# Pre-summing part of the second-column w_down blocks during the attention loop, through a third pass over the staging buffers

A Trainium2 kernel in raw Bass, reviewed for correctness before it was run.

## The reference

~~~python
import jax, jax.numpy as jnp
from jax import lax
import numpy as np
D_MODEL = 2048
BATCH = 1
SEQ = 512
DEPTH = 1
CHUNK = 64
N_MIXERS = 2
HEAD_DIM = 128
N_HEADS = D_MODEL // HEAD_DIM
Q_BLOCK = 128
POOL_WINDOWS = (2, 4, 8, 16)
N_POOL_GROUPS = len(POOL_WINDOWS)
POOL_GROUP = D_MODEL // N_POOL_GROUPS
D_FF = -(-8 * D_MODEL // (3 * 256)) * 256
N_FOX_LAYERS = (DEPTH + N_MIXERS - 1) // N_MIXERS
N_POOL_LAYERS = DEPTH // N_MIXERS
RMS_EPS = 1e-6
NEG_INF = -1e30
kernel_name = "fox_pool_hybrid_encoder"
def rmsnorm(x, g):
    xf = x.astype(jnp.float32)
    y = xf * lax.rsqrt(jnp.mean(xf * xf, axis=-1, keepdims=True) + RMS_EPS)
    return (y * g.astype(jnp.float32)).astype(x.dtype)
def forgetting_attention(h, w_in, b_f, g_q, g_k, w_out):
    B, S, D = h.shape
    proj = jnp.einsum('bsd,de->bse', h, w_in)
    q = proj[..., :D].reshape(B, S, N_HEADS, HEAD_DIM)
    k = proj[..., D:2 * D].reshape(B, S, N_HEADS, HEAD_DIM)
    v = proj[..., 2 * D:3 * D].reshape(B, S, N_HEADS, HEAD_DIM)
    f_logit = proj[..., 3 * D:]
    q = rmsnorm(q, g_q)
    k = rmsnorm(k, g_k)
    log_f = jax.nn.log_sigmoid((f_logit + b_f).astype(jnp.float32))
    c = jnp.cumsum(log_f, axis=1).transpose(0, 2, 1)
    nb = S // Q_BLOCK
    q_blocks = q.reshape(B, nb, Q_BLOCK, N_HEADS, HEAD_DIM).transpose(1, 0, 2, 3, 4)
    c_blocks = c.reshape(B, N_HEADS, nb, Q_BLOCK).transpose(2, 0, 1, 3)
    starts = jnp.arange(nb) * Q_BLOCK
    k_pos = jnp.arange(S)
    scale = HEAD_DIM ** -0.5
    def block(args):
        qb, cb, start = args
        s = jnp.einsum('bqhd,bkhd->bhqk', qb, k).astype(jnp.float32) * scale
        s = s + (cb[..., :, None] - c[..., None, :])
        q_pos = start + jnp.arange(Q_BLOCK)
        s = jnp.where(q_pos[:, None] >= k_pos[None, :], s, NEG_INF)
        p = jax.nn.softmax(s, axis=-1).astype(v.dtype)
        return jnp.einsum('bhqk,bkhd->bqhd', p, v)
    o = lax.map(block, (q_blocks, c_blocks, starts))
    o = o.transpose(1, 0, 2, 3, 4).reshape(B, S, D)
    return jnp.einsum('bsd,de->bse', o, w_out)
def multiscale_pool(h, w, b, scale):
    B, S, D = h.shape
    hf = h.astype(jnp.float32)
    cs = jnp.concatenate([jnp.zeros((B, 1, D), jnp.float32), jnp.cumsum(hf, axis=1)], axis=1)
    t = jnp.arange(S)
    means = []
    for g, win in enumerate(POOL_WINDOWS):
        csg = cs[..., g * POOL_GROUP:(g + 1) * POOL_GROUP]
        lo = jnp.maximum(t + 1 - win, 0)
        cnt = (t + 1 - lo).astype(jnp.float32)
        means.append((csg[:, t + 1] - csg[:, lo]) / cnt[None, :, None])
    y = (jnp.concatenate(means, axis=-1) - hf).astype(h.dtype)
    y = jnp.einsum('bsgc,gce->bsge', y.reshape(B, S, N_POOL_GROUPS, POOL_GROUP), w).reshape(B, S, D)
    return (y + b) * scale
def swiglu(h, w_gu, w_down):
    gu = jnp.einsum('bsd,df->bsf', h, w_gu)
    gate, up = gu[..., :D_FF], gu[..., D_FF:]
    return jnp.einsum('bsf,fd->bsd', jax.nn.silu(gate) * up, w_down)
def setup_inputs(seed: int = 0) -> dict:
    key = jax.random.key(seed)
    ks = jax.random.split(key, 13)
    f32 = jnp.float32
    D = D_MODEL
    x = jax.random.normal(ks[0], (BATCH, SEQ, D), f32)
    mix_norm_g = 1.0 + 0.02 * jax.random.normal(ks[1], (DEPTH, D), f32)
    ffn_norm_g = 1.0 + 0.02 * jax.random.normal(ks[2], (DEPTH, D), f32)
    fox_w_in = jax.random.normal(ks[3], (N_FOX_LAYERS, D, 3 * D + N_HEADS), f32) * D ** -0.5
    fox_b_f = 2.0 + 0.5 * jax.random.normal(ks[4], (N_FOX_LAYERS, N_HEADS), f32)
    fox_q_norm_g = 1.0 + 0.02 * jax.random.normal(ks[5], (N_FOX_LAYERS, HEAD_DIM), f32)
    fox_k_norm_g = 1.0 + 0.02 * jax.random.normal(ks[6], (N_FOX_LAYERS, HEAD_DIM), f32)
    fox_w_out = jax.random.normal(ks[7], (N_FOX_LAYERS, D, D), f32) * D ** -0.5
    pool_w = jax.random.normal(ks[8], (N_POOL_LAYERS, N_POOL_GROUPS, POOL_GROUP, POOL_GROUP), f32) * POOL_GROUP ** -0.5
    pool_b = 0.01 * jax.random.normal(ks[9], (N_POOL_LAYERS, D), f32)
    pool_scale = 1.0 + 0.02 * jax.random.normal(ks[10], (N_POOL_LAYERS, D), f32)
    ffn_w_gate_up = jax.random.normal(ks[11], (DEPTH, D, 2 * D_FF), f32) * D ** -0.5
    ffn_w_down = jax.random.normal(ks[12], (DEPTH, D_FF, D), f32) * D_FF ** -0.5
    return {"x": x, "mix_norm_g": mix_norm_g, "ffn_norm_g": ffn_norm_g,
            "fox_w_in": fox_w_in, "fox_b_f": fox_b_f, "fox_q_norm_g": fox_q_norm_g,
            "fox_k_norm_g": fox_k_norm_g, "fox_w_out": fox_w_out,
            "pool_w": pool_w, "pool_b": pool_b, "pool_scale": pool_scale,
            "ffn_w_gate_up": ffn_w_gate_up, "ffn_w_down": ffn_w_down}
def reference(x, mix_norm_g, ffn_norm_g, fox_w_in, fox_b_f, fox_q_norm_g, fox_k_norm_g,
              fox_w_out, pool_w, pool_b, pool_scale, ffn_w_gate_up, ffn_w_down):
    for i in range(DEPTH):
        j = i // N_MIXERS
        h = rmsnorm(x, mix_norm_g[i])
        if i % N_MIXERS == 0:
            x = x + forgetting_attention(h, fox_w_in[j], fox_b_f[j], fox_q_norm_g[j],
                                         fox_k_norm_g[j], fox_w_out[j])
        else:
            x = x + multiscale_pool(h, pool_w[j], pool_b[j], pool_scale[j])
        h = rmsnorm(x, ffn_norm_g[i])
        x = x + swiglu(h, ffn_w_gate_up[i], ffn_w_down[i])
    return x
_drawn_inputs = setup_inputs
def setup_inputs(seed=0):
    import zlib
    import numpy as np
    out = dict(_drawn_inputs(seed))
    spreads = {}
    factors = {'mix_norm_g': 4.2, 'ffn_norm_g': 4.006, 'fox_q_norm_g': 7.391, 'fox_k_norm_g': 8.0}
    for name, (base, spread) in spreads.items():
        noise = np.random.default_rng([zlib.crc32(name.encode()), seed]).standard_normal(out[name].shape)
        drawn = base * np.exp(spread * noise) if base else spread * noise
        out[name] = __import__('jax').numpy.asarray(drawn.astype(out[name].dtype))
    for name, factor in factors.items():
        out[name] = (out[name] * factor).astype(out[name].dtype)
    return out
~~~

## The kernel before

This version passed the check below.

Parts that the change does not touch are left out, as marked.

~~~python
from contextlib import ExitStack
import numpy as np
import concourse.bass as bass
from concourse import mybir
P = 128
F32 = mybir.dt.float32
F32R = mybir.dt.float32r
ALU = mybir.AluOpType
ACT = mybir.ActivationFunctionType
AX = mybir.AxisListType
EPS = 1e-6
NEG_INF = -1e30
BIG = 3.0e38
def encoder_layer(nc, x, mix_g, ffn_g, w_in, b_f, g_q, g_k, w_out, w_gu, w_down, y):
    S, D = x.shape
    NH = b_f.shape[1]
    HD = g_q.shape[1]
    FF = w_down.shape[0]
    NT = S // P
    KU = 4
    KG = D // (KU * P)
    NK = D // P
    CW = 512
    HW = S // 2
    ND = D // CW
    NP = FF // CW
    QKV = 3 * HD
    assert NT == 4 and KG == 4 and ND == 4 and HD == P and S == CW and NH == 16 and FF % CW == 0
    U_OUT = KG * NH
    U_FFN = U_OUT + KG * ND
    B_OUT, B_FFN = 4 * NH, 4 * NH + 4 * ND
    OFF = [0, 128, 384, 768]
    SW = 1280
    NSTEP = FF // (2 * P)
    BLOCKS = [8, 7, 7]
    FIRST = [0, 8, 15]
    R_DOWN = NP
    NR = NP + 2 * len(BLOCKS)
    ROUND_K = [8] * NP + [k for k in BLOCKS for _ in range(2)]
    BASE = [sum(2 * k for k in ROUND_K[:r]) for r in range(NR + 1)]
    UNITS = [(r, g, j) for r in range(NR) for g in range(2) for j in range(ROUND_K[r])]
    NU = len(UNITS)
    LANDED, HI_COUNT, T_COUNT = [], [], []
    in_slot, his, ts = [0] * 4, 0, 0
    for n, (r_, g_, j_) in enumerate(UNITS):
        in_slot[n % 4] += 32
        LANDED.append(in_slot[n % 4])
        T_COUNT.append(ts)
        his += 1 + g_
        ts += g_ and (r_ < R_DOWN or (r_ - R_DOWN) % 2 == 1)
        HI_COUNT.append(his)
    A11, A12, S4, S2, S1, S3, A22, A21 = range(8)
    dram_c = nc.dram_tensor("c_scratch", (NH, S), F32, kind="Internal").ap()
    dram_forms = nc.dram_tensor("forms_scratch", (NSTEP, P, 7, HW), F32, kind="Internal").ap()
    PRE_FIRST, PRE_END = 2, 2 + FF // CW
    dram_t = nc.dram_tensor("t_scratch", (PRE_END, 2, P, 4, CW), F32, kind="Internal").ap()
    dram_x1 = nc.dram_tensor("x1_scratch", (ND, P, NT, CW), F32, kind="Internal").ap()
    ctx = ExitStack()
    with ctx:
        def at(name, offset, shape, dt=F32):
            return nc.alloc_sbuf_tensor_at(name, shape, dt, offset=offset)
        def sem(name):
            return ctx.enter_context(nc.semaphore(name))
        AREA_A = 16512
        AREA_W = AREA_A + 8 * 14336
        AREA_S = AREA_W + 57344
        AREA_C = AREA_S + 32768
        a_form = at("a_form", AREA_A, [P, 8, 2, 7, HW], F32R)
# ... lines 69 to 94 left out
        act_t = at("act_t", AREA_A + 49152, [P, KG, 2, KU, S], F32R)
        pre = [at("pre_w", AREA_W + 49152, [P, 4, CW]), at("pre_rows", AREA_S + 24576, [P, 4, CW])]
        w_raw = at("w_raw", AREA_W, [P, 2, KU, CW])
        w_lo = at("w_lo", AREA_W + 16384, [P, 2, KU, CW], F32R)
# ... lines 99 to 113 left out
        def small(name, shape, dt=F32):
# ... lines 115 to 119 left out
            assert place[0] <= 229344
            return at(name, offset, shape, dt)
        junk_act = small("junk_act", [P, 2, CW])
        ident = small("ident", [P, P])
# ... lines 124 to 142 left out
        def a_hi(k):
            return act_t[:, k // KU, 0, k % KU, :]
        def a_lo(k):
            return act_t[:, k // KU, 1, k % KU, :]
        G = [ctx.enter_context(nc.psum_tensor(f"gemm{i}", [P, CW], F32)) for i in range(4)]
        X = [ctx.enter_context(nc.psum_tensor(f"aux{i}", [P, CW], F32)) for i in range(4)]
# ... lines 149 to 189 left out
        f_ld = [sem(f"f_loaded{s}") for s in range(4)]
        pre_ld, pre_stored = [sem("pre_loaded0"), sem("pre_loaded1")], [sem("pre_stored0"), sem("pre_stored1")]
        pre_step = sem("pre_step")
        t_step, f_hi_done, f_lo_done = sem("t_step"), sem("f_hi_done"), sem("f_lo_done")
        unit_done, product_done = sem("unit_done"), sem("product_done")
# ... lines 195 to 211 left out
        c22_out = [sem("c22_out0"), sem("c22_out1")]
        f32 = lambda ap: ap.bitcast(F32)
        x_cols = x.rearrange("(t p) (d c) -> d p t c", p=P, c=CW)
        y_cols = y.rearrange("(t p) (d c) -> d p t c", p=P, c=CW)
        rows_flat = rows[:].rearrange("p d t c -> p (d t c)")
        def landed(pair, j, in_proj):
            n = pair + j // 2 + 1
            return 48 * n if in_proj else 16 * n + 32 * (U_OUT // 2)
        def fixed(n):
            return isinstance(n, int)
        def wait_product(engine, r, second, nth):
            last = 7 if second else 5
# ... lines 224 to 227 left out
        PIECES = [((0, 0), (R_DOWN + 1, 0, 2), (R_DOWN + 1, 0, 1)),
# ... lines 229 to 235 left out
        PIECE_ADD, PIECE_LOAD = {}, {}
        for k, (_, add, (r_, g_, j_)) in enumerate(PIECES):
            PIECE_ADD[add] = k
            PIECE_LOAD[BASE[r_] + g_ * ROUND_K[r_] + j_] = k
        def early_piece(k):
            return rows[:, 1 + k // 2 * 2, k % 2 * 2:k % 2 * 2 + 2]
        LOADS_0 = [(0, 0, 0, 4), (0, 1, 1, 5), (0, 2, 4, 11), (0, 3, 7, 14), (0, 4, 8, 13), (0, 5, 9, 18), (0, 6, 10, 18), (0, 7, 12, 19), (1, 0, 13, 18), (1, 1, 13, 21), (1, 2, 11, 17), (1, 3, 15, 24), (1, 4, 14, 19), (1, 5, 18, 26), (1, 6, 21, 28), (1, 7, 23, 30)]
        LOADS_1 = [(0, 0, 0, 5), (0, 1, 1, 6), (0, 2, 5, 11), (0, 3, 7, 12), (0, 4, 10, 14), (0, 5, 8, 13), (0, 6, 11, 17), (1, 0, 9, 14), (1, 1, 12, 18), (1, 2, 13, 20), (1, 3, 14, 18), (1, 4, 14, 19), (1, 5, 14, 19), (1, 6, 17, 26)]
        LOADS_2 = [(0, 0, 0, 4), (0, 1, 1, 9), (0, 2, 6, 11), (0, 3, 6, 11), (0, 4, 8, 12), (0, 5, 7, 12), (0, 6, 9, 16), (1, 0, 9, 17), (1, 1, 11, 17), (1, 2, 10, 18), (1, 3, 14, 18), (1, 4, 12, 21), (1, 5, 13, 24), (1, 6, 18, 25)]
        LOADS = [LOADS_0, LOADS_1, LOADS_2]
        LOAD_AT, SPLIT_AT, SPLIT_NTH = {}, {}, {}
        for b in range(len(BLOCKS)):
            first = BASE[R_DOWN - 1 + 2 * b]
            for g, j, at, split in LOADS[b]:
                LOAD_AT.setdefault(first + at, []).append((b, g, j))
                SPLIT_AT.setdefault(first + split, []).append((b, g, j))
        for n in sorted(SPLIT_AT):
            for s in SPLIT_AT[n]:
                SPLIT_NTH[s] = len(SPLIT_NTH)
        assert len(SPLIT_NTH) == 2 * NSTEP
        def summed_early(r):
            return r >= R_DOWN and (r - R_DOWN) % 2 == 0
        w_down_v = w_down.rearrange("(g r i p) (c x) -> g i p r c x", r=2, i=2, p=P, c=2)
        block = ctx.enter_context(nc.Block())
        @block.sync
        def _(sp):
            def load(pair, j, dst, src):
                if not (fixed(pair) and 2 * pair + j < 2):
                    sp.wait_ge(w_lo_done, 2 * (2 * pair + j - 1))
                sp.dma_start(dst, src).then_inc(w_ld[j % 2], 16)
            w_in_v = w_in[:, 0:3 * D].rearrange("(g k p) (s c) -> g p k s c", k=KU, p=P, c=D)
            w_out_v = w_out.rearrange("(g k p) (d c) -> d g p k c", k=KU, p=P, c=CW)
            def load_in(h, kg):
                for s in range(3):
                    load(2 * h, kg, w_raw[:, kg % 2, :, s * HD:(s + 1) * HD],
                         w_in_v[kg, :, :, s, bass.ts(h, HD)])
            def load_c(h):
                if not (fixed(h) and h == 0):
                    sp.wait_ge(bias_done, h)
                sp.dma_start(c_key[:], dram_c[bass.ds(h, 1), :].broadcast_to((P, S)))\
                    .then_inc(ckey_ld, 16)
            for k, x_sem, w_sem in ((0, x_half_ld, w_half_ld), (2, x_ld[0], w_ld[0])):
# ... lines 278 to 312 left out
            def load_forms(b, g, j):
                step = FIRST[b] + j
                sp.wait_ge(forms_stored[step % 2], 16 * (step // 2 + 1))
                if g == 0:
                    sp.dma_start(a_raw[j][:, 0:3], dram_forms[step][:, 0:3]).then_inc(first_ld[j], 16)
                else:
                    sp.dma_start(a_raw[j][:, 3:7], dram_forms[step][:, 3:7]).then_inc(second_ld[j], 16)
            for n in range(NU):
                r, g, j = UNITS[n]
                s = n % 4
                if n in (0, 1):
                    sp.wait_ge(w_lo_done, 2 * (U_OUT + 15 + n))
                elif n in (2, 3):
                    sp.wait_ge(slot_done, 4 * (U_OUT + 13 + n))
                else:
                    sp.wait_ge(unit_done, n - 3)
                if r < R_DOWN:
                    src, col = w_gu_v[j // 2, j % 2], r * CW
                else:
                    step = FIRST[(r - R_DOWN) // 2] + j
                    src, col = w_down_v[step // 2, step % 2], (r - R_DOWN) % 2 * CW
                if g == 0:
                    sp.dma_start(f_raw[:, s, 0:2], src[:, :, 0, col:col + CW]).then_inc(f_ld[s], 16)
                    sp.dma_start(f_raw[:, s, 2], src[:, 1, 1, col:col + CW]).then_inc(f_ld[s], 16)
                elif not summed_early(r):
                    for half in range(2):
                        sp.dma_start(f_raw[:, s, 2 * half:2 * half + 2], src[:, half, :, col:col + CW])\
                            .then_inc(f_ld[s], 16)
                else:
                    if r == R_DOWN and j == 0:
                        for b in range(2):
                            sp.wait_ge(pre_stored[b], 16 + 8 * NSTEP)
                    made = dram_t[PRE_FIRST + step // 2, step % 2]
                    for half in range(2):
                        sp.dma_start(f_raw[:, s, 2 * half:2 * half + 2], made[:, 2 * half:2 * half + 2])\
                            .then_inc(f_ld[s], 16)
                if n == 3:
                    store_x1(ND - 1)
                for which in LOAD_AT.get(n - 4, []):
                    load_forms(*which)
                if n in PIECE_LOAD:
                    k = PIECE_LOAD[n]
                    d, half = PIECES[k][0]
                    src = dram_x1[d][:, 2 * half:2 * half + 2]
                    if k == 0:
                        for m in range(ND):
# ... lines 359 to 361 left out
                    if k < 3:
                        sp.dma_start(early_piece(k), src).then_inc(early_ld[k], 16)
                    elif k < 7:
                        sp.wait_ge(piece_added, k)
                        sp.dma_start(x1_piece[:], src).then_inc(piece_ld, 16)
                    else:
                        sp.wait_ge(x1_p2, 4)
                        sp.dma_start(p2_kept[:], src).then_inc(last_piece_ld, 16)
            sp.wait_ge(x1_p1, NR - 1 - R_DOWN)
            sp.dma_start(y_cols[0][:, 0:2], rows[:, 0, 0:2]).then_inc(y_stored, 16)
# ... lines 372 to 389 left out
        def _(pool):
# ... lines 391 to 419 left out
            def bias(h):
                if not (fixed(h) and h == 0):
                    pool.wait_ge(max_done, NT * h)
                pool.wait_ge(ckey_ld, 16 * (h + 1))
                on_its_own(pool)
                g.tensor_copy(c_query[:], c_cols[:, :, bass.ds(h, 1)].rearrange("p t o -> p (t o)"))\
                    .then_inc(bias_step, 1)
                pool.wait_ge(bias_step, 2 * h + 1)
# ... lines 428 to 470 left out
        def _(pe):
# ... lines 472 to 530 left out
            ATTN = {0: [("qk", 0), ("qk", 1)], 1: [("qk", 2)], 2: [("qk", 3)], 4: [("scores",)],
                    9: [("prob",)], 11: [("v",)]}
            ATTN_SECOND = {0: [("qk", 0)], 1: [("qk", 1)], 2: [("qk", 2)], 3: [("qk", 3)],
                           5: [("scores",)], 10: [("prob",)], 12: [("v",)]}
            ATTN_LAST = {0: [("qk", 0), ("qk", 1)], 1: [("qk", 2)], 2: [("qk", 3)], 3: [("scores",)],
# ... lines 536 to 583 left out
            def x_split(kg):
                return lambda k: pe.wait_ge(tr_lo, KU * kg + k + 1)
            def in_chunk(h, second=False):
                for kg in range(KG):
                    wait_unit(2 * h, kg)
# ... lines 589 to 669 left out
            def free_p5(r, t):
                if r == 0:
                    pe.wait_ge(xform_read, 16)
                elif r <= R_DOWN:
                    pe.wait_ge(hidden_read, 4 * r)
                else:
# ... lines 676 to 682 left out
            def hidden_transposes(r, i):
# ... lines 684 to 688 left out
                for half in range(2):
                    for t in range(NT):
                        src = (h_top if t < 2 else h_bot)[:, t % 2, bass.ts(2 * half + i, P)]
                        last = nc.tensor.transpose(bank_d[half][:, bass.ts(t, P)], src, ident[:])
                    last.then_inc(hidden_tr, 1)
            for n in range(NU):
                r, g, j = UNITS[n]
                b = (r - R_DOWN) // 2
                pe.wait_ge(f_lo_done, n + 1)
# ... lines 698 to 701 left out
                if g == 0:
                    product(n, A11, 0, bank_a, free_p1, False)
                    product(n, A12, 1, bank_b, free_p2, False)
                    product(n, S4, 2, bank_c, free_p3, True)
                    if r == 0 and j < 2:
# ... lines 707 to 709 left out
                else:
                    if j == 0:
                        product(n, S1, 0, bank_d, free_p5, False)
                        product(n, S2, 3, bank_a, free_p6, False)
                    else:
                        product(n, S2, 3, bank_a, free_p6, False)
                        product(n, S1, 0, bank_d, free_p5, False)
                    product(n, S3, 1, bank_b, free_p7, False)
                    product(n, A22, 2, bank_c, free_p4, True)
        @block.scalar
        def _(act):
            a = nc.scalar
            def split_hi(pair, j, half, in_proj=False, first=False):
                width = QKV if in_proj else CW
                if first and j == 0:
                    act.wait_ge(w_ld[0] if half else w_half_ld, 48)
                elif half == 0:
                    act.wait_ge(w_ld[j % 2], landed(pair, j, in_proj))
                    if not (fixed(pair) and 2 * pair + j < 2):
                        act.wait_ge(slot_done, 4 * (2 * pair + j - 1))
                k = slice(2 * half, 2 * half + 2)
# ... lines 731 to 739 left out
            load_wf(0)
            for dst, src in ((gain_rows[0:NK, :], mix_g.rearrange("o (k p) -> (o k) p", p=P)),
                             (gain_rows[NK:2 * NK, :], ffn_g.rearrange("o (k p) -> (o k) p", p=P)),
                             (gain_rows[2 * NK:2 * NK + 1, :], g_q),
                             (gain_rows[2 * NK + 1:2 * NK + 2, :], g_k)):
                act.dma_start(dst, src).then_inc(gain_ld, 16)
            act.dma_start(b_f_all[:], b_f.broadcast_to((P, NH))).then_inc(bf_ld, 16)
            def transposed_hi(n, kg, i):
# ... lines 748 to 778 left out
                for n, (bank, o, w) in enumerate(((X[1], 0, 512), (X[2], 512, 384), (X[3], 896, 384))):
                    act.wait_ge(pT_done, 3 * h + n + 1)
                    a.activation(pT_hi[:, o:o + w], bank[:, 0:w], ACT.Copy).then_inc(pT_hi_done, 1)
            def out_read(h):
                act.wait_ge(o_done, h + 1)
                a.activation(rows_flat[:, bass.ts(h, S)], X[0][:], ACT.Copy).then_inc(o_read, 1)
            def heads_hi(h0, n, u):
                act.wait_ge(slot_done, 4 * (u + 1))
                act.wait_ge(o_read, h0 + n)
                a.activation(act_t[:, h0 // KU, 0, h0 % KU:h0 % KU + n].rearrange("p h c -> p (h c)"),
                             rows_flat[:, h0 * S:(h0 + n) * S], ACT.Copy).then_inc(oT_hi_done, 1)
            def load_blocks(h, u):
                act.wait_ge(pre_stored[u], 16 * (h - PRE_FIRST) + 16)
                src = w_down_v[bass.ds(h - PRE_FIRST, 1), u].rearrange("o p r c x -> (o p) r c x")
                for r in range(2):
                    act.dma_start(pre[u][:, 2 * r:2 * r + 2], src[:, r, :, 0:CW]).then_inc(pre_ld[u], 16)
            def store_sums(h, u):
                act.wait_ge(pre_step, 6 * (h - PRE_FIRST) + 3 * u + 3)
                dst = dram_t[bass.ds(h, 1), u].rearrange("o p f x -> (o p) f x")
                act.dma_start(dst, pre[u][:]).then_inc(pre_stored[u], 16)
            def in_chunk(h, second=False, last=False, sums=False):
                for s in range(16):
                    kg = s // 4
                    if s == 0:
                        evac(h - 1, 3)
                        if second:
                            act.wait_ge(zabs_done, 1)
                            a.activation(z_log[:], z_abs[:], ACT.Exp, scale=-1.0).then_inc(zexp_done, 1)
                            act.wait_ge(zexp_done, 1)
                            a.activation(z_abs[:], z_log[:], ACT.Ln, bias=1.0).then_inc(zlog_done, 1)
                    if s % 2 == 0:
                        split_hi(2 * h, kg + 1, s % 4 // 2, in_proj=not (last and kg == 3))
                    if sums and s in (0, 2):
                        load_blocks(h, s // 2)
                    if s == 3:
                        if second:
                            act.wait_ge(c_done, 1)
                            a.activation(c_rows[:], X[2][0:NH, :], ACT.Copy).then_inc(crow_read, 1)
                        qk_split(h - 1)
                    if s == 6:
                        exps(h - 1)
                    if s == (11 if second else 10):
                        prob_split(h - 1)
                    if s == (13 if second else 12):
                        if not (second or sums):
                            act.wait_ge(pre_stored[1], 16 + 8 * NSTEP)
                        out_read(h - 1)
                    if sums and s in (8, 13):
                        store_sums(h, {8: 0, 13: 1}[s])
                    if last and s in (6, 9, 13):
                        g = {6: 0, 9: 1, 13: 2}[s]
                        heads_hi(4 * g, 2, KG * h + g)
                        heads_hi(4 * g + 2, 2, KG * h + g)
                    if s >= 13:
                        evac(h, s - 13)
            act.wait_ge(gain_T, 1)
            a.activation(gain[:], G[0][:, 0:2 * NK + 2], ACT.Copy).then_inc(gain_done, 1)
            act.wait_ge(gain_done, 1)
            a.activation(gain_q[:], gain[:, 2 * NK:2 * NK + 1], ACT.Copy, scale=float(HD) ** -0.5)
            for half in range(2):
                transposed_hi(0, 0, 2 * half)
                transposed_hi(0, 0, 2 * half + 1)
                if half == 0:
                    act.wait_ge(wf_ld[0], 16)
                split_hi(0, 0, half, in_proj=True, first=True)
                if half == 0:
                    for kg in range(1, KG):
                        load_wf(kg)
# ... lines 847 to 860 left out
            for b in range(2):
                act.sem_inc(pre_stored[b], 16)
            with act.Fori(PRE_FIRST, PRE_END) as h:
                in_chunk(h, sums=True)
            with act.Fori(PRE_END, NH - 1) as h:
                in_chunk(h)
            in_chunk(NH - 1, last=True)
# ... lines 868 to 885 left out
            def weights_hi(n):
                r, g, j = UNITS[n]
                if n < 2:
                    act.wait_ge(slot_done, 4 * (U_OUT + 15 + n))
                elif n == 2:
                    act.wait_ge(aform_lo, 6)
                else:
                    act.wait_ge(unit_done, n - 2)
                if g == 0:
                    act.wait_ge(f_ld[n % 4], LANDED[n])
                    a.activation(f_hi[:, n % 3, 0:3], f_raw[:, n % 4, 0:3], ACT.Copy).then_inc(f_hi_done, 1)
                else:
                    if not summed_early(r):
                        act.wait_ge(t_step, 3 * T_COUNT[n] + 1)
                    else:
                        act.wait_ge(f_ld[n % 4], LANDED[n])
                    a.activation(f_hi[:, n % 3, 0:2], f_raw[:, n % 4, 0:2], ACT.Copy).then_inc(f_hi_done, 1)
            for d in range(ND):
                for s in range(16):
                    if s == 0 and d == 0:
                        evac(NH - 1, 3)
                    if s == 0 and d > 0:
                        x1_squares(d - 1, 3)
                    if s % 2 == 0 and not (d == ND - 1 and s >= 12):
                        split_hi(U_OUT // 2, KG * d + s // 4 + 1, s % 4 // 2)
                    if d == 0:
# ... lines 912 to 922 left out
                            a.activation(a_hi(NH - 1), X[0][:], ACT.Copy).then_inc(oT_hi_done, 1)
                    for q, at_d, at_s in ((0, 1, 4), (1, 1, 10), (2, 2, 4), (3, 2, 10), (4, 3, 6), (5, 3, 10)):
                        if d == at_d and s == at_s:
                            form_read(q, fa_x)
                    for q, at_d, at_s in ((0, 1, 6), (1, 1, 12), (2, 2, 6), (3, 3, 4), (4, 3, 8), (5, 3, 12)):
                        if d == at_d and s == at_s:
                            form_hi(q, fa_x)
                    if d == ND - 1 and s == 13:
                        weights_hi(0)
                    if s >= 13:
                        x1_squares(d, s - 13)
            def weights_hi_rest(n):
                if not summed_early(UNITS[n][0]):
                    act.wait_ge(t_step, 3 * T_COUNT[n] + 3)
                a.activation(f_hi[:, n % 3, 2:4], f_raw[:, n % 4, 2:4], ACT.Copy).then_inc(f_hi_done, 1)
            def read_p1_p2(r):
                n, b = (r - R_DOWN) % 2, (r - R_DOWN) // 2
                p1 = u_two if r < R_DOWN else junk_act
                if r < R_DOWN:
                    p2 = c_one
                else:
                    p2 = rows[:, n, 0:2] if b == 0 else p2_kept
                if r == 0:
                    act.wait_ge(x1_stored[1], 16)
                    act.wait_ge(aform_lo, 7)
                elif r < R_DOWN:
                    act.wait_ge(forms_stored[0], 16 * r)
                elif r > R_DOWN:
                    act.wait_ge(x1_p1, r - R_DOWN)
                for t in range(2):
                    wait_product(act, r, False, t)
                    a.activation(p1[:, t], bank_a[t][:], ACT.Copy).then_inc(p1_read, 1)
                if r == R_DOWN + 1:
# ... lines 956 to 960 left out
                for t in range(2):
                    wait_product(act, r, False, 2 + t)
                    a.activation(p2[:, t], bank_b[t][:], ACT.Copy).then_inc(p2_read, 1)
            def read_p3(r):
# ... lines 965 to 973 left out
                for t in range(2):
                    wait_product(act, r, False, 4 + t)
                    a.activation(p3[:, t], bank_c[t][:], ACT.Copy).then_inc(p3_read, 1)
            def first_block_read(r):
# ... lines 978 to 1006 left out
            def store_forms(r, i):
                step = 2 * (r - 1) + i
                act.wait_ge(form_done, 8 + step + 1)
                act.dma_start(dram_forms[step], (fa_a, fa_b)[i][:, 0:7]).then_inc(forms_stored[i], 16)
            def down_forms_hi(b, g, j):
                act.wait_ge((second_ld if g else first_ld)[j], 16 * (b + 1))
# ... lines 1013 to 1015 left out
            x1_squares(ND - 1, 3)
            for n in range(NU):
                r, g, j = UNITS[n]
                hidden = 1 <= r <= R_DOWN
                last = j == ROUND_K[r] - 1
# ... lines 1021 to 1023 left out
                if g == 0 and last:
                    read_p1_p2(r)
                if n + 2 < NU:
                    weights_hi(n + 2)
                if n + 2 < NU and UNITS[n + 2][1] == 1:
                    weights_hi_rest(n + 2)
                if g == 0 and last:
# ... lines 1031 to 1058 left out
        def _(dve):
            v = nc.vector
            def split_lo(pair, j, half, width=CW, first=False):
                dve.wait_ge(w_hi_done, 2 * (2 * pair + j) + half + 1)
                k = slice(2 * half, 2 * half + 2)
# ... lines 1064 to 1068 left out
                v.tensor_tensor(w_lo[:, j % 2, k, 0:width], w_raw[:, j % 2, k, 0:width],
                                f32(w_hi[:, j % 2, k, 0:width]), ALU.subtract).then_inc(w_lo_done, 1)
            def scaled_lo(out, src, scale, hi):
                return v.scalar_tensor_tensor(out, src, scale, f32(hi), ALU.mult, ALU.subtract)
            def transposed_lo(n, kg, i):
                k = KU * kg + i
# ... lines 1075 to 1077 left out
            def row_sums(n):
                dve.wait_ge(ssx_done, NT * ND * (n + 1))
                v.tensor_reduce(ss_sum[:], ss_x[:], AX.X, ALU.add).then_inc(sum_done, 1)
            def evac(h, t, first=False):
                dve.wait_ge(evac_act, NT * h + t + 1)
                if first:
# ... lines 1084 to 1087 left out
                scaled_lo(v_lo[:, t], G[t][:, 2 * HD:QKV], rms_x[:, t:t + 1], v_hi[:, t])\
                    .then_inc(bank_free, 1)
                if not (fixed(h) and NT * h + t == 0):
                    dve.wait_ge(ssqk_done, NT * h + t)
                for s in range(2):
# ... lines 1093 to 1107 left out
            def biased_scores(h):
                dve.wait_ge(bias_done, h + 1)
                on_its_own(dve)
                src = [X[2][:, 0:128], X[2][:, 128:384], X[3][:, 0:384], X[0][:, 0:512]]
                for i in range(NT):
                    if i != 1:
                        dve.wait_ge(score_done, 3 * h + max(i, 1))
                        on_its_own(dve)
                    c = slice(OFF[i], OFF[i] + P * (i + 1))
                    v.tensor_tensor_reduce(out=prob[:, c], in0=src[i], in1=bias_t[:, c], scale=-1.0,
                                           scalar=BIG, op0=ALU.add, op1=ALU.min,
                                           accum_out=neg_max[:, i:i + 1]).then_inc(max_done, 1)
# ... lines 1120 to 1139 left out
                    .then_inc(oT_lo_done, 1)
            def log_forget():
                dve.wait_ge(z_done, NT)
                v.scalar_tensor_tensor(z_abs[:], z[:], -1.0, z[:], ALU.mult, ALU.max).then_inc(zabs_done, 1)
                dve.wait_ge(zlog_done, 1)
                v.scalar_tensor_tensor(logf[:], z[:], 0.0, z_abs[:], ALU.min, ALU.subtract)\
                    .then_inc(logf_done, 1)
                dve.wait_ge(logf_done, 1)
                v.tensor_copy(logf_hi[:], logf[:]).then_inc(logf_hi_done, 1)
                dve.wait_ge(logf_hi_done, 1)
                v.tensor_tensor(logf_lo[:], logf[:], f32(logf_hi[:]), ALU.subtract).then_inc(logf_split, 1)
            def pre_sums(h, u):
                f = pre[u]
                dve.wait_ge(pre_ld[u], 32 * (h - PRE_FIRST) + 32)
                on_its_own(dve)
                v.tensor_tensor(f[:, 0:2], f[:, 0:2], f[:, 1:4:2], ALU.add).then_inc(pre_step, 1)
                dve.wait_ge(pre_step, 6 * (h - PRE_FIRST) + 3 * u + 1)
                on_its_own(dve)
                v.tensor_tensor(f[:, 3], f[:, 0], f[:, 3], ALU.add).then_inc(pre_step, 1)
                dve.wait_ge(pre_step, 6 * (h - PRE_FIRST) + 3 * u + 2)
                on_its_own(dve)
                v.tensor_tensor(f[:, 2], f[:, 3], f[:, 2], ALU.add).then_inc(pre_step, 1)
            def in_chunk(h, second=False, last=False, sums=False):
                for s in range(16):
                    kg = s // 4
                    if s == 0:
                        normalise_qk(h - 1, 2)
                        evac(h - 1, 3, first=second)
                        if second:
                            log_forget()
                    if s % 2 == 0:
                        split_lo(2 * h, kg + 1, s % 4 // 2, CW if last and kg == 3 else QKV)
                    if s == 0:
                        normalise_qk(h - 1, 3)
                    if sums and s in (7, 11):
                        pre_sums(h, {7: 0, 11: 1}[s])
                    if s == 3:
                        if second:
# ... lines 1178 to 1181 left out
                    if s == (7 if second else 5):
                        biased_scores(h - 1)
                    if s == 8:
                        normalise_prob(h - 1)
                    if s == (11 if second else 10):
                        prob_split(h - 1)
                    if last and s in (6, 9, 13):
                        g = {6: 0, 9: 1, 13: 2}[s]
                        heads_lo(4 * g, 2)
                        heads_lo(4 * g + 2, 2)
                    if s >= 13:
                        evac(h, s - 13)
                    if s >= 14:
                        normalise_qk(h, s - 14)
            dve.wait_ge(consts, 2)
            v.tensor_copy(causal_r[:], causal[:]).then_inc(causal_done, 1)
            for half in range(2):
                transposed_lo(0, 0, 2 * half)
                transposed_lo(0, 0, 2 * half + 1)
                split_lo(0, 0, half, QKV, first=True)
            for kg in range(KG):
                for half in range(2):
                    split_lo(0, kg + 1, half, QKV, first=kg < KG - 1)
                if kg < KG - 1:
                    for i in range(KU):
# ... lines 1207 to 1212 left out
            in_chunk(1, second=True)
            with dve.Fori(PRE_FIRST, PRE_END) as h:
                in_chunk(h, sums=True)
            with dve.Fori(PRE_END, NH - 1) as h:
                in_chunk(h)
            in_chunk(NH - 1, last=True)
# ... lines 1219 to 1237 left out
            def weights_lo(n):
                g = UNITS[n][1]
                dve.wait_ge(f_hi_done, HI_COUNT[n])
                v.tensor_tensor(f_lo[:, n % 4, 0:3 + g], f_raw[:, n % 4, 0:3 + g],
                                f32(f_hi[:, n % 3, 0:3 + g]), ALU.subtract).then_inc(f_lo_done, 1)
            for d in range(ND):
                for s in range(16):
# ... lines 1245 to 1247 left out
                    if s == 0 and d > 0:
                        x1_add(d - 1, 3)
                    if s % 2 == 0 and not (d == ND - 1 and s >= 12):
                        split_lo(U_OUT // 2, KG * d + s // 4 + 1, s % 4 // 2)
                    if d == 0:
# ... lines 1253 to 1336 left out
            def hidden_sums(r, i):
                step = 2 * (r - 1) + i
                dve.wait_ge(hidden_read, 2 * step + 2)
                block_sums(8 + step, (fa_a, fa_b)[i])
            def down_forms_lo(b, g, j):
# ... lines 1342 to 1459 left out
                    v.tensor_tensor(x3, x3, x4, ALU.add).then_inc(c_out, 1)
            def last_bottom(r):
                n = (r - R_DOWN) % 2
                for t in range(2):
                    dve.wait_ge(x2_p5, 2 * (r - R_DOWN) + t + 1)
                    x2, x4 = rows[:, n, 2 + t], rows[:, 2 + n, 2 + t]
                    v.tensor_tensor(x2, x2, x4, ALU.subtract).then_inc(x2_x4, 1)
            x1_add(ND - 1, 3)
            for n in range(NU):
                r, g, j = UNITS[n]
                hidden = 1 <= r <= R_DOWN
                last = j == ROUND_K[r] - 1
                sums = n + 2 < NU and UNITS[n + 2][1] == 1 and not summed_early(UNITS[n + 2][0])
                lo_first = (g == 0 and j >= ROUND_K[r] - 2) or (g == 1 and j == 0)
                if sums and not lo_first:
                    sums_t1_t3(n + 2)
                if n + 1 < NU:
                    if lo_first and UNITS[n + 1][1] == 1:
                        weights_lo_halves(n + 1)
                    else:
                        weights_lo(n + 1)
                if sums and lo_first:
                    sums_t1_t3(n + 2)
                if sums:
                    sums_t2_t4(n + 2)
                if g == 0:
# ... lines 1486 to 1547 left out
_INS = ["x", "mix_norm_g", "ffn_norm_g", "fox_w_in", "fox_b_f", "fox_q_norm_g", "fox_k_norm_g",
        "fox_w_out", "ffn_w_gate_up", "ffn_w_down"]
def kernel(**inputs):
    import concourse.bacc as _bacc
    from concourse.bass_utils import run_bass_kernel_spmd as _run
    nc = _bacc.Bacc("TRN2", target_bir_lowering=False, num_devices=1)
    arrays, aps = {}, {}
    for name in _INS:
# ... lines 1556 to 1559 left out
        aps[name] = nc.dram_tensor(f"in_{name}", a.shape, mybir.dt.from_np(a.dtype),
                                   kind="ExternalInput").ap()
    shape = arrays["in_x"].shape
    y = nc.dram_tensor("out_y", shape, F32, kind="ExternalOutput").ap()
    encoder_layer(nc, *[aps[n] for n in _INS], y)
    r = _run(nc, [arrays], core_ids=[0])
    return r.results[0]["out_y"].reshape(inputs["x"].shape)
~~~

## The change

The kernel already computes the Strassen-style sums of the w_down blocks for even down rounds during heads 2 to 12 and parks them in `dram_t`. This change adds a third block per trip: the even-numbered step's second column half goes through `pre[0]` again and into a third slot of `dram_t`. Odd down rounds then load ready sums for even steps, which takes those sums off VectorE in the down projection. The semaphore counts, `T_COUNT` and the `summed_early` test are rewritten per unit to match.

~~~diff
--- before.py
+++ after.py
@@ -39,22 +39,26 @@
     ROUND_K = [8] * NP + [k for k in BLOCKS for _ in range(2)]
     BASE = [sum(2 * k for k in ROUND_K[:r]) for r in range(NR + 1)]
     UNITS = [(r, g, j) for r in range(NR) for g in range(2) for j in range(ROUND_K[r])]
     NU = len(UNITS)
+    def early_sums(r, j):
+        if r < R_DOWN:
+            return False
+        return (r - R_DOWN) % 2 == 0 or (FIRST[(r - R_DOWN) // 2] + j) % 2 == 0
     LANDED, HI_COUNT, T_COUNT = [], [], []
     in_slot, his, ts = [0] * 4, 0, 0
     for n, (r_, g_, j_) in enumerate(UNITS):
         in_slot[n % 4] += 32
         LANDED.append(in_slot[n % 4])
         T_COUNT.append(ts)
         his += 1 + g_
-        ts += g_ and (r_ < R_DOWN or (r_ - R_DOWN) % 2 == 1)
+        ts += g_ and not early_sums(r_, j_)
         HI_COUNT.append(his)
     A11, A12, S4, S2, S1, S3, A22, A21 = range(8)
     dram_c = nc.dram_tensor("c_scratch", (NH, S), F32, kind="Internal").ap()
     dram_forms = nc.dram_tensor("forms_scratch", (NSTEP, P, 7, HW), F32, kind="Internal").ap()
     PRE_FIRST, PRE_END = 2, 2 + FF // CW
-    dram_t = nc.dram_tensor("t_scratch", (PRE_END, 2, P, 4, CW), F32, kind="Internal").ap()
+    dram_t = nc.dram_tensor("t_scratch", (PRE_END, 3, P, 4, CW), F32, kind="Internal").ap()
     dram_x1 = nc.dram_tensor("x1_scratch", (ND, P, NT, CW), F32, kind="Internal").ap()
     ctx = ExitStack()
     with ctx:
         def at(name, offset, shape, dt=F32):
@@ -252,10 +256,10 @@
         for n in sorted(SPLIT_AT):
             for s in SPLIT_AT[n]:
                 SPLIT_NTH[s] = len(SPLIT_NTH)
         assert len(SPLIT_NTH) == 2 * NSTEP
-        def summed_early(r):
-            return r >= R_DOWN and (r - R_DOWN) % 2 == 0
+        def summed_early(n):
+            return early_sums(UNITS[n][0], UNITS[n][2])
         w_down_v = w_down.rearrange("(g r i p) (c x) -> g i p r c x", r=2, i=2, p=P, c=2)
         block = ctx.enter_context(nc.Block())
         @block.sync
         def _(sp):
@@ -333,17 +337,17 @@
                     src, col = w_down_v[step // 2, step % 2], (r - R_DOWN) % 2 * CW
                 if g == 0:
                     sp.dma_start(f_raw[:, s, 0:2], src[:, :, 0, col:col + CW]).then_inc(f_ld[s], 16)
                     sp.dma_start(f_raw[:, s, 2], src[:, 1, 1, col:col + CW]).then_inc(f_ld[s], 16)
-                elif not summed_early(r):
+                elif not summed_early(n):
                     for half in range(2):
                         sp.dma_start(f_raw[:, s, 2 * half:2 * half + 2], src[:, half, :, col:col + CW])\
                             .then_inc(f_ld[s], 16)
                 else:
                     if r == R_DOWN and j == 0:
-                        for b in range(2):
-                            sp.wait_ge(pre_stored[b], 16 + 8 * NSTEP)
-                    made = dram_t[PRE_FIRST + step // 2, step % 2]
+                        sp.wait_ge(pre_stored[0], 16 + 16 * NSTEP)
+                        sp.wait_ge(pre_stored[1], 16 + 8 * NSTEP)
+                    made = dram_t[PRE_FIRST + step // 2, step % 2 if (r - R_DOWN) % 2 == 0 else 2]
                     for half in range(2):
                         sp.dma_start(f_raw[:, s, 2 * half:2 * half + 2], made[:, 2 * half:2 * half + 2])\
                             .then_inc(f_ld[s], 16)
                 if n == 3:
@@ -787,16 +791,21 @@
                 act.wait_ge(o_read, h0 + n)
                 a.activation(act_t[:, h0 // KU, 0, h0 % KU:h0 % KU + n].rearrange("p h c -> p (h c)"),
                              rows_flat[:, h0 * S:(h0 + n) * S], ACT.Copy).then_inc(oT_hi_done, 1)
             def load_blocks(h, u):
-                act.wait_ge(pre_stored[u], 16 * (h - PRE_FIRST) + 16)
-                src = w_down_v[bass.ds(h - PRE_FIRST, 1), u].rearrange("o p r c x -> (o p) r c x")
+                if u == 1:
+                    act.wait_ge(pre_stored[1], 16 * (h - PRE_FIRST) + 16)
+                else:
+                    act.wait_ge(pre_stored[0], 32 * (h - PRE_FIRST) + 8 * u + 16)
+                src = w_down_v[bass.ds(h - PRE_FIRST, 1), u % 2].rearrange("o p r c x -> (o p) r c x")
+                col = u // 2 * CW
                 for r in range(2):
-                    act.dma_start(pre[u][:, 2 * r:2 * r + 2], src[:, r, :, 0:CW]).then_inc(pre_ld[u], 16)
+                    act.dma_start(pre[u % 2][:, 2 * r:2 * r + 2], src[:, r, :, col:col + CW])\
+                        .then_inc(pre_ld[u % 2], 16)
             def store_sums(h, u):
-                act.wait_ge(pre_step, 6 * (h - PRE_FIRST) + 3 * u + 3)
+                act.wait_ge(pre_step, 9 * (h - PRE_FIRST) + 3 * u + 3)
                 dst = dram_t[bass.ds(h, 1), u].rearrange("o p f x -> (o p) f x")
-                act.dma_start(dst, pre[u][:]).then_inc(pre_stored[u], 16)
+                act.dma_start(dst, pre[u % 2][:]).then_inc(pre_stored[u % 2], 16)
             def in_chunk(h, second=False, last=False, sums=False):
                 for s in range(16):
                     kg = s // 4
                     if s == 0:
@@ -824,14 +833,18 @@
                             act.wait_ge(pre_stored[1], 16 + 8 * NSTEP)
                         out_read(h - 1)
                     if sums and s in (8, 13):
                         store_sums(h, {8: 0, 13: 1}[s])
+                    if sums and s == 10:
+                        load_blocks(h, 2)
                     if last and s in (6, 9, 13):
                         g = {6: 0, 9: 1, 13: 2}[s]
                         heads_hi(4 * g, 2, KG * h + g)
                         heads_hi(4 * g + 2, 2, KG * h + g)
                     if s >= 13:
                         evac(h, s - 13)
+                    if sums and s == 15:
+                        store_sums(h, 2)
             act.wait_ge(gain_T, 1)
             a.activation(gain[:], G[0][:, 0:2 * NK + 2], ACT.Copy).then_inc(gain_done, 1)
             act.wait_ge(gain_done, 1)
             a.activation(gain_q[:], gain[:, 2 * NK:2 * NK + 1], ACT.Copy, scale=float(HD) ** -0.5)
@@ -894,9 +907,9 @@
                 if g == 0:
                     act.wait_ge(f_ld[n % 4], LANDED[n])
                     a.activation(f_hi[:, n % 3, 0:3], f_raw[:, n % 4, 0:3], ACT.Copy).then_inc(f_hi_done, 1)
                 else:
-                    if not summed_early(r):
+                    if not summed_early(n):
                         act.wait_ge(t_step, 3 * T_COUNT[n] + 1)
                     else:
                         act.wait_ge(f_ld[n % 4], LANDED[n])
                     a.activation(f_hi[:, n % 3, 0:2], f_raw[:, n % 4, 0:2], ACT.Copy).then_inc(f_hi_done, 1)
@@ -931,9 +944,9 @@
                         weights_hi(0)
                     if s >= 13:
                         x1_squares(d, s - 13)
             def weights_hi_rest(n):
-                if not summed_early(UNITS[n][0]):
+                if not summed_early(n):
                     act.wait_ge(t_step, 3 * T_COUNT[n] + 3)
                 a.activation(f_hi[:, n % 3, 2:4], f_raw[:, n % 4, 2:4], ACT.Copy).then_inc(f_hi_done, 1)
             def read_p1_p2(r):
                 n, b = (r - R_DOWN) % 2, (r - R_DOWN) // 2
@@ -1148,16 +1161,19 @@
                 v.tensor_copy(logf_hi[:], logf[:]).then_inc(logf_hi_done, 1)
                 dve.wait_ge(logf_hi_done, 1)
                 v.tensor_tensor(logf_lo[:], logf[:], f32(logf_hi[:]), ALU.subtract).then_inc(logf_split, 1)
             def pre_sums(h, u):
-                f = pre[u]
-                dve.wait_ge(pre_ld[u], 32 * (h - PRE_FIRST) + 32)
+                f = pre[u % 2]
+                if u == 1:
+                    dve.wait_ge(pre_ld[1], 32 * (h - PRE_FIRST) + 32)
+                else:
+                    dve.wait_ge(pre_ld[0], 64 * (h - PRE_FIRST) + 16 * u + 32)
                 on_its_own(dve)
                 v.tensor_tensor(f[:, 0:2], f[:, 0:2], f[:, 1:4:2], ALU.add).then_inc(pre_step, 1)
-                dve.wait_ge(pre_step, 6 * (h - PRE_FIRST) + 3 * u + 1)
+                dve.wait_ge(pre_step, 9 * (h - PRE_FIRST) + 3 * u + 1)
                 on_its_own(dve)
                 v.tensor_tensor(f[:, 3], f[:, 0], f[:, 3], ALU.add).then_inc(pre_step, 1)
-                dve.wait_ge(pre_step, 6 * (h - PRE_FIRST) + 3 * u + 2)
+                dve.wait_ge(pre_step, 9 * (h - PRE_FIRST) + 3 * u + 2)
                 on_its_own(dve)
                 v.tensor_tensor(f[:, 2], f[:, 3], f[:, 2], ALU.add).then_inc(pre_step, 1)
             def in_chunk(h, second=False, last=False, sums=False):
                 for s in range(16):
@@ -1190,8 +1206,10 @@
                         heads_lo(4 * g, 2)
                         heads_lo(4 * g + 2, 2)
                     if s >= 13:
                         evac(h, s - 13)
+                    if sums and s == 13:
+                        pre_sums(h, 2)
                     if s >= 14:
                         normalise_qk(h, s - 14)
             dve.wait_ge(consts, 2)
             v.tensor_copy(causal_r[:], causal[:]).then_inc(causal_done, 1)
@@ -1468,9 +1486,9 @@
             for n in range(NU):
                 r, g, j = UNITS[n]
                 hidden = 1 <= r <= R_DOWN
                 last = j == ROUND_K[r] - 1
-                sums = n + 2 < NU and UNITS[n + 2][1] == 1 and not summed_early(UNITS[n + 2][0])
+                sums = n + 2 < NU and UNITS[n + 2][1] == 1 and not summed_early(n + 2)
                 lo_first = (g == 0 and j >= ROUND_K[r] - 2) or (g == 1 and j == 0)
                 if sums and not lo_first:
                     sums_t1_t3(n + 2)
                 if n + 1 < NU:
~~~

## The check

The check is the build for the chip, then a run in the instruction-level simulator with its race detector on. The run must end, and the outputs must be finite and agree with the reference within bounds. The ways it can end:

A. it passes
B. a data race: two accesses to the same memory (SBUF, PSUM or DRAM) that nothing orders, a PSUM bank conflict among them
C. a semaphore race: a wait that different increments can meet, or an increment or clear that is not ordered with a wait and can change what the wait sees
D. deadlock or hang: instructions wait on each other for ever, whether the build finds the cycle, the simulator stops, or the run times out
E. NaN or inf turns up in an output or on the way
F. wrong values: finite, but they differ from the reference by more than the check allows
G. a read of memory that was never written or still holds another tile's data, or an access out of bounds
H. the build refuses the kernel: no space, an operand or instruction that the hardware rules do not allow, or a check of the builder such as low-precision accumulation
I. the chip stops the program with an error

## The review, before the run

Sizes: FF = 5632, so NP = 11, NSTEP = 22 and PRE_END = 13. The loop runs 11 trips, h = 2..12; let k = h - 2.

**`pre_stored[0]`.** It starts at 16 and gains 32 per trip.
- Load u=0 waits for 32k+16, which covers every earlier store.
- Load u=2 waits for 32k+8·2+16 = 32k+32, which includes this trip's u=0 store.
- The total is 16+32·11 = 368. SP waits for `16 + 16 * NSTEP` = 368. Exact.

**`pre_stored[1]`.** The total is 16+16·11 = 192, and both final waits use 192. Safe.

**`pre_ld`.** Slot 0 gains 64 per trip, with waits at 64k+32 and 64k+64. Slot 1 gains 32, with a wait at 32k+32. Each wait needs all outstanding increments, so no partial count can satisfy it.

**`pre_step`.** Nine per trip, and VectorE runs u=0, 1, 2 at s=7, 11, 13. The waits 9k+3u+1, +2 and +3 match that order.

**Deadlock.** ScalarE stores u=0 at s=8, loads u=2 at s=10 and stores u=2 at s=15. VectorE sums u=2 at s=13, after `evac(h, 0)`. That evac needs only ScalarE's s=13 evac, which precedes the s=15 wait. No cycle.

**Layout and indices.** u=2 reads `w_down_v[h-2, 0]` at columns CW:2CW, the even step of an odd round. It stores to `dram_t[h, 2]`, and SP reads `dram_t[PRE_FIRST + step // 2, 2]` only when the step is even. The four-block order equals the direct load's. The second dimension is now 3, so it is in bounds. Every slot read was written.

**Down rounds.** `T_COUNT` skips exactly the units for which `sums` is false. `LANDED` stays at 32 per unit. For early units ScalarE waits on `f_ld`, and VectorE follows through `f_hi_done`, as even rounds already did. All visible `summed_early` calls pass a unit number.

**`pre[1]`.** It covers the rows of heads 12 to 15. `act.wait_ge(pre_stored[1], 16 + 8 * NSTEP)` still precedes `out_read(12)`. Safe.

**`pre[0]` after the loop: least trusted.** It occupies AREA_W+49152 to +57344. The declarations of `f_hi` and `fa_x` are not shown, but the waits place them.
- `f_raw` takes 32 KiB over `w_raw` and `w_lo`. `f_hi` takes three 8 KiB slots from AREA_W+32768, and its third slot is exactly `pre[0]`.
- `weights_hi(2)` waits for `aform_lo` 6, so that slot first holds `fa_x`. ScalarE first writes it with `form_read(0, fa_x)` at d=1, s=4.

The last DMA reading `pre[0]` must finish before that write. The only visible wait for the final `pre_stored[0]` is SP's, at r == R_DOWN, long after.

In the old version the last `pre[0]` store was issued at s=8 of h=12. The last `pre[1]` store followed at s=13 on the same ScalarE queue. ScalarE's wait for `pre_stored[1]` in chunk 13 then covered the earlier store's read by queue order. The Trainium skill's page "DMA: Bandwidth & Descriptors" says that, within one queue of one engine, a later descriptor's completion means earlier ones have finished reading.

Now the last `pre[0]` store, `store_sums(h, 2)`, is issued at s=15, after the last `pre[1]` store. The `pre_stored[1]` wait says nothing about it. ScalarE's latest wait on `pre_stored[0]` is 32·10+32 = 352, the count before the last store. The step from 352 to 368 has no waiter before `fa_x` is written.

In time the gap is several chunks, so values should survive. An order-based detector would still report a write against an unfinished DMA read. An unchanged wait on `pre_stored[0]` for 192 in the omitted lines would be no help, because 192 is now reached halfway. The change passes only if omitted code orders this reuse, or if the detector accepts distance in time.

**Numerics.** The same sums in the same format, only earlier. No new risk.

Chances: A 0.42, B 0.46, C 0.03, D 0.02, E 0.01, F 0.02, G 0.01, H 0.02, I 0.01

Forecast: B

## The result

The version failed with a data race.

~~~text
RaceCondition: Single-core race (core 0)
WRITE(fa_x_86) without proper synchronization with prior op READ(pre_w_78) that updates pre_stored0 to 368, but this WRITE only waited on pre_stored0 >= 352. The prior op is SDMA packets on HWDGE queue of Activation (qActDynamicHW) engines 0,1,2,3,4,5,6,7,8,9,10,11,12,13,14,15 (#107 on engine 0).
Prior Instruction I-10021 : ACT DMACopy out=[dt.float32@t_scratch_set:R[Activation_tmp_10019][[2048, 128], [1, 2048]], R64[Activation_bcreg1_lo:Activation_bcreg1_hi]] in=[dt.float32@pre_w_78_set:[[2048, 128], [1, 2048]], R64[Activation_bcreg1_lo:Activation_bcreg1_hi]] queue=qActDynamicHW mode=Copy oob_is_err=True cce_op=AluOpType.bypass single_packet=False ant_dge_precooked=True  update:S[pre_stored0]+=16
Current Instruction I-10281 : ACT Activation wait:S[xform_tr]>=1 out=[dt.float32@fa_x_86_set:[[2048, 128], [1792, 2], [1, 256]]] in=[dt.float32@aux2_set:[[512, 128], [1, 512]], 0, dt.float32@gain_98_set+16:[[34, 128], [1, 1]], 0] func=ActivationFunctionType.Copy  update:S[xform_read]++1
~~~

## The repair

A later version passed the same check. Against the failing version:

~~~diff
--- before.py
+++ after.py
@@ -875,18 +875,20 @@
                 act.sem_inc(pre_stored[b], 16)
             with act.Fori(PRE_FIRST, PRE_END) as h:
                 in_chunk(h, sums=True)
             with act.Fori(PRE_END, NH - 1) as h:
                 in_chunk(h)
             in_chunk(NH - 1, last=True)
             def form_read(q, fa):
                 d, i = q // 2, q % 2
                 act.wait_ge(xform_tr, 2 * q + 1)
+                if q == 0:
+                    act.wait_ge(pre_stored[0], 16 + 16 * NSTEP)
                 if 0 < q < 6:
                     act.wait_ge(aform_lo, q)
                 if q >= 6:
                     act.wait_ge(x1_stored[7 - q], 16)
                 k = NK + 4 * d + i
                 a.activation(fa[:, 0:8:7], bank_d[0][:].rearrange("p (b c) -> p b c", b=2), ACT.Copy,
                              scale=gain[:, k:k + 1]).then_inc(xform_read, 1)
                 act.wait_ge(xform_tr, 2 * q + 2)
                 a.activation(fa[:, 1:7:5], bank_d[1][:].rearrange("p (b c) -> p b c", b=2), ACT.Copy,
~~~

## Why

**The fault.** The SBUF bytes of `pre[0]` (`pre_w`) are used again as `fa_x` in the output projection. The change makes a new DMA the last reader of `pre[0]`, and nothing waits for that DMA before `fa_x` is written.

**The arithmetic.** `pre_stored[0]` starts at 16, and each of the 11 trips, h = 2..12, now adds 32.
- Before trip h = 12 it stands at 16 + 32·10 = 336.
- The u = 0 store of that trip, issued at s = 8, brings it to 352.
- `load_blocks(12, 2)` at s = 10 waits for 32·10 + 8·2 + 16 = 352. That is ScalarE's last wait on this semaphore.
- `store_sums(h, 2)` at s = 15 issues the final store, which brings it to 368.

The value 368 therefore fixes the prior instruction as the u = 2 store of trip h = 12. It is a DMA from `pre_w` to `t_scratch` on ScalarE's queue.

The reported write waits for `xform_tr` >= 1 and reads its scale at `gain` column 16. In `form_read` that is q = 0: `2 * q + 1` is 1 and `NK + 4 * d + i` is 16. The call stands at d = 1, s = 4 of the output projection. It follows the store in ScalarE's order, but issuing a DMA does not wait for it to finish. Hence the message "this WRITE only waited on pre_stored0 >= 352".

SP does wait for the full count with `sp.wait_ge(pre_stored[0], 16 + 16 * NSTEP)`. That wait comes at r == R_DOWN and protects SP's load from `dram_t`. It does not order ScalarE's much earlier write.

**Why the old version passed.** Its visible lines hold no ScalarE wait for the final count of `pre_stored[0]` either. ScalarE's last visible wait on that semaphore was for 176 of 192. The likely cover is `act.wait_ge(pre_stored[1], 16 + 8 * NSTEP)` in chunk 13. The last `pre[1]` store, at s = 13, then followed the last `pre[0]` store, at s = 8, on the same queue, so its completion implied that the earlier read was over. The change puts a `pre[0]` store after it, at s = 15, and that cover is lost. This account of the old pass fits the code, but no tool message states it.

**The repair.** It adds only this to `form_read`:

`if q == 0:` / `act.wait_ge(pre_stored[0], 16 + 16 * NSTEP)`

The value is 16 + 16·22 = 368, the final count, so no partial completion can meet it. The wait stands on the writing engine, ahead of the first activation into `fa_x`. Later ScalarE writes follow it in program order.

This is a cure: the write really waits until the DMA has finished with the buffer. It cannot deadlock, because the store it waits for was issued earlier by ScalarE itself, after VectorE's sums for that trip. The repair has no unrelated lines. All the change's other counts and indices stayed as they were and passed.

**Not settled.** The simulator stopped at the first race, so the failing run does not show whether other accesses to these bytes would also have been reported. In the passing run the detector reported none. Putting the same wait beside the `pre_stored[1]` wait in chunk 13 should work as well; that is not run.

## On a chip

The code gives no ordering, so harm is possible: a late enough DMA would store form data into `dram_t[12, 2]`, and the down projection would use wrong sums for step 20 in the odd round. It is unlikely in practice, since the store is issued at the end of head 12 and the write comes after chunks 13 to 15 and the first column of the output projection. This rests on the code; no chip run is shown.

## The review in hindsight

The review forecast B and named the right pair. The deciding step was to ask, for each staging buffer, who waits for its last DMA after the loop: "The step from 352 to 368 has no waiter before `fa_x` is written." The tool message repeats both numbers and both buffers.

Two pieces of work made that step possible. The review inferred the overlap of `fa_x` with `pre[0]` from offsets and waits, and the message confirms it. It also noticed that the order of the two last stores had flipped, from s = 8 then s = 13 to s = 13 then s = 15, so the wait on `pre_stored[1]` no longer stood for both.

It did not stop at the balanced totals. It recorded 368 against SP's wait as exact and still looked for a wait on the engine that reuses the memory. Its near-even odds for a pass rested on an open point that it stated, namely whether an omitted line orders the reuse. No real flaw stands out.

## What to carry to other kernels

When a change adds a later DMA on a buffer, find the next user of those bytes under any name, and check that the engine which writes them waits for the new final count, or for something that implies it. A correct total waited for by another engine, later and for another purpose, does not protect the reuse. Check also whether an existing wait covered the buffer only because its DMA was issued after this one on the same queue; the Trainium skill's page "DMA: Bandwidth & Descriptors" gives the completion semaphore as the ordering a kernel author has. Moving or adding a store can remove such cover without touching any wait.
